# GLA stage: attention scores of each 128-token tile and the scaled copies of q and k that feed them

A Trainium2 kernel in raw Bass, reviewed for correctness before it was run.

## The reference

~~~python
import jax, jax.numpy as jnp
from jax import lax
import numpy as np
D_MODEL = 1024
BATCH = 1
SEQ = 2048
DEPTH = 1
NORM_EPS = 1e-6
D_MIX = 2 * D_MODEL
GLA_HEADS = 4
GLA_DK = D_MODEL // (2 * GLA_HEADS)
GLA_DV = D_MODEL // GLA_HEADS
GLA_KEY = GLA_HEADS * GLA_DK
GLA_VAL = GLA_HEADS * GLA_DV
GLA_GATE_RANK = 16
GLA_TAU = 16.0
GLA_CHUNK = 64
SSD_INNER = D_MIX - GLA_VAL
SSD_HEAD_DIM = 64
SSD_HEADS = SSD_INNER // SSD_HEAD_DIM
SSD_GROUPS = 2
SSD_STATE = 128
SSD_CONV = 4
SSD_CHUNK = 128
SSD_CONV_DIM = SSD_INNER + 2 * SSD_GROUPS * SSD_STATE
PROJ_SIZES = (GLA_KEY, GLA_KEY, GLA_VAL, GLA_VAL, GLA_GATE_RANK,
              SSD_INNER, SSD_CONV_DIM, SSD_HEADS)
D_PROJ = sum(PROJ_SIZES)
PROJ_SPLITS = tuple(sum(PROJ_SIZES[:i + 1]) for i in range(len(PROJ_SIZES) - 1))
kernel_name = "hybrid_gla_ssd_parallel_heads"
def rms_norm(x, w, eps=NORM_EPS):
    xf = x.astype(jnp.float32)
    y = xf * lax.rsqrt(jnp.mean(xf * xf, axis=-1, keepdims=True) + eps)
    return (y * w.astype(jnp.float32)).astype(x.dtype)
def causal_depthwise_conv(u, w, b):
    out = lax.conv_general_dilated(
        u, w[:, None, :], window_strides=(1,), padding=[(w.shape[0] - 1, 0)],
        dimension_numbers=('NWC', 'WIO', 'NWC'), feature_group_count=u.shape[-1])
    return out + b
def gla_chunked(q, k, v, log_a):
    Bsz, T, H, K = q.shape
    V = v.shape[-1]
    C = GLA_CHUNK
    N = T // C
    q, k, log_a = [t.reshape(Bsz, N, C, H, K) for t in (q, k, log_a)]
    v = v.reshape(Bsz, N, C, H, V)
    b = jnp.cumsum(log_a, axis=2)
    b_last = b[:, :, -1:]
    q_dec = q * jnp.exp(b)
    k_dec = k * jnp.exp(-b)
    k_end = k * jnp.exp(b_last - b)
    causal = jnp.tril(jnp.ones((C, C), dtype=bool))
    att = jnp.einsum('bnihk,bnjhk->bnhij', q_dec, k_dec)
    att = jnp.where(causal, att, 0.0)
    o = jnp.einsum('bnhij,bnjhv->bnihv', att, v)
    kv = jnp.einsum('bnjhk,bnjhv->bnhkv', k_end, v)
    decay = jnp.exp(b_last[:, :, 0])
    def step(S, inp):
        kv_n, d_n = inp
        return S * d_n[..., None] + kv_n, S
    S0 = jnp.zeros((Bsz, H, K, V), q.dtype)
    _, S_prev = lax.scan(step, S0, (jnp.moveaxis(kv, 1, 0), jnp.moveaxis(decay, 1, 0)))
    S_prev = jnp.moveaxis(S_prev, 0, 1)
    o = o + jnp.einsum('bnihk,bnhkv->bnihv', q_dec, S_prev)
    return o.reshape(Bsz, T, H, V)
def ssd_chunked(x, dt, A, Bm, Cm):
    Bsz, T, H, P = x.shape
    G, N = Bm.shape[2], Bm.shape[3]
    Hg = H // G
    L = SSD_CHUNK
    nc = T // L
    x = x.reshape(Bsz, nc, L, G, Hg, P)
    dt = dt.reshape(Bsz, nc, L, G, Hg)
    Bm = Bm.reshape(Bsz, nc, L, G, N)
    Cm = Cm.reshape(Bsz, nc, L, G, N)
    a_cum = jnp.cumsum(dt * A.reshape(G, Hg), axis=2)
    causal = jnp.tril(jnp.ones((L, L), dtype=bool))
    seg = a_cum[:, :, :, None] - a_cum[:, :, None]
    decay_ij = jnp.exp(jnp.where(causal[:, :, None, None], seg, -jnp.inf))
    cb = jnp.einsum('bcign,bcjgn->bcijg', Cm, Bm)
    w = cb[..., None] * decay_ij * dt[:, :, None]
    y = jnp.einsum('bcijgh,bcjghp->bcighp', w, x)
    decay_end = jnp.exp(a_cum[:, :, -1:] - a_cum)
    states = jnp.einsum('bcjgn,bcjghp->bcghpn', Bm, (decay_end * dt)[..., None] * x)
    chunk_decay = jnp.exp(a_cum[:, :, -1])
    def step(S, inp):
        st, d = inp
        return S * d[..., None, None] + st, S
    S0 = jnp.zeros((Bsz, G, Hg, P, N), x.dtype)
    _, S_prev = lax.scan(step, S0, (jnp.moveaxis(states, 1, 0), jnp.moveaxis(chunk_decay, 1, 0)))
    S_prev = jnp.moveaxis(S_prev, 0, 1)
    y = y + jnp.einsum('bcign,bcghpn,bcigh->bcighp', Cm, S_prev, jnp.exp(a_cum))
    return y.reshape(Bsz, T, H, P)
def setup_inputs(seed: int = 0) -> dict:
    key = jax.random.key(seed)
    ks = jax.random.split(key, 20)
    f32 = jnp.float32
    nrm = lambda k, shape, s: jax.random.normal(k, shape, f32) * s
    dt0 = jnp.exp(jax.random.uniform(ks[10], (DEPTH, SSD_HEADS), f32,
                                     np.log(1e-3).astype(np.float32), np.log(1e-1).astype(np.float32)))
    return {
        "x": nrm(ks[0], (BATCH, SEQ, D_MODEL), 1.0),
        "c": nrm(ks[1], (BATCH, D_MODEL), 1.0),
        "ada_w": nrm(ks[2], (DEPTH, D_MODEL, 3 * D_MODEL), D_MODEL ** -0.5),
        "ada_b": nrm(ks[3], (DEPTH, 3 * D_MODEL), 0.01),
        "pre_norm_w": 1.0 + nrm(ks[4], (DEPTH, D_MODEL), 0.1),
        "w_in": nrm(ks[5], (DEPTH, D_MODEL, D_PROJ), D_MODEL ** -0.5),
        "gla_gate_w2": nrm(ks[6], (DEPTH, GLA_GATE_RANK, GLA_KEY), GLA_GATE_RANK ** -0.5),
        "gla_gate_b": nrm(ks[7], (DEPTH, GLA_KEY), 0.1),
        "gla_norm_w": 1.0 + nrm(ks[8], (DEPTH, GLA_DV), 0.1),
        "conv_w": nrm(ks[9], (DEPTH, SSD_CONV, SSD_CONV_DIM), SSD_CONV ** -0.5),
        "conv_b": nrm(ks[11], (DEPTH, SSD_CONV_DIM), 0.01),
        "dt_bias": dt0 + jnp.log(-jnp.expm1(-dt0)),
        "a_log": jnp.log(jax.random.uniform(ks[12], (DEPTH, SSD_HEADS), f32, 1.0, 16.0)),
        "d_skip": 1.0 + nrm(ks[13], (DEPTH, SSD_HEADS), 0.1),
        "ssd_norm_w": 1.0 + nrm(ks[14], (DEPTH, SSD_INNER), 0.1),
        "w_out": nrm(ks[15], (DEPTH, D_MIX, D_MODEL), D_MIX ** -0.5),
        "post_norm_w": 1.0 + nrm(ks[16], (DEPTH, D_MODEL), 0.1),
    }
def reference(x, c, ada_w, ada_b, pre_norm_w, w_in, gla_gate_w2, gla_gate_b, gla_norm_w,
              conv_w, conv_b, dt_bias, a_log, d_skip, ssd_norm_w, w_out, post_norm_w):
    f32 = jnp.float32
    Bsz, T, _ = x.shape
    c_act = jax.nn.silu(c)
    for i in range(DEPTH):
        ada = c_act @ ada_w[i] + ada_b[i]
        shift, scale, gate = jnp.split(ada, 3, axis=-1)
        h = rms_norm(x, pre_norm_w[i]) * (1.0 + scale[:, None]) + shift[:, None]
        proj = h @ w_in[i]
        q, k, v, g, gate_lr, z, xbc, dt_raw = jnp.split(proj, PROJ_SPLITS, axis=-1)
        qh = q.reshape(Bsz, T, GLA_HEADS, GLA_DK).astype(f32) * (GLA_DK ** -0.5)
        kh = k.reshape(Bsz, T, GLA_HEADS, GLA_DK).astype(f32)
        vh = v.reshape(Bsz, T, GLA_HEADS, GLA_DV).astype(f32)
        log_a = jax.nn.log_sigmoid((gate_lr @ gla_gate_w2[i] + gla_gate_b[i]).astype(f32)) / GLA_TAU
        o = gla_chunked(qh, kh, vh, log_a.reshape(Bsz, T, GLA_HEADS, GLA_DK))
        o = rms_norm(o, gla_norm_w[i]).astype(x.dtype).reshape(Bsz, T, GLA_VAL)
        o = o * jax.nn.silu(g)
        xbc = jax.nn.silu(causal_depthwise_conv(xbc, conv_w[i], conv_b[i]))
        xs, Bm, Cm = jnp.split(xbc, [SSD_INNER, SSD_INNER + SSD_GROUPS * SSD_STATE], axis=-1)
        dt = jax.nn.softplus(dt_raw.astype(f32) + dt_bias[i].astype(f32))
        A = -jnp.exp(a_log[i].astype(f32))
        xs_h = xs.reshape(Bsz, T, SSD_HEADS, SSD_HEAD_DIM).astype(f32)
        y = ssd_chunked(xs_h, dt, A,
                        Bm.reshape(Bsz, T, SSD_GROUPS, SSD_STATE).astype(f32),
                        Cm.reshape(Bsz, T, SSD_GROUPS, SSD_STATE).astype(f32))
        y = y + d_skip[i].astype(f32)[:, None] * xs_h
        y = y.reshape(Bsz, T, SSD_INNER).astype(x.dtype) * jax.nn.silu(z)
        y = rms_norm(y.reshape(Bsz, T, SSD_GROUPS, SSD_INNER // SSD_GROUPS),
                     ssd_norm_w[i].reshape(SSD_GROUPS, SSD_INNER // SSD_GROUPS))
        y = y.reshape(Bsz, T, SSD_INNER)
        mixed = jnp.concatenate([o, y], axis=-1) @ w_out[i]
        x = x + gate[:, None] * rms_norm(mixed, post_norm_w[i])
    return x
_drawn_inputs = setup_inputs
def setup_inputs(seed=0):
    import zlib
    import numpy as np
    out = dict(_drawn_inputs(seed))
    spreads = {}
    factors = {'ada_b': 4.112, 'conv_b': 8.0, 'd_skip': 20.717}
    for name, (base, spread) in spreads.items():
        noise = np.random.default_rng([zlib.crc32(name.encode()), seed]).standard_normal(out[name].shape)
        drawn = base * np.exp(spread * noise) if base else spread * noise
        out[name] = __import__('jax').numpy.asarray(drawn.astype(out[name].dtype))
    for name, factor in factors.items():
        out[name] = (out[name] * factor).astype(out[name].dtype)
    return out
~~~

## The kernel before

This version passed the check below.

Parts that the change does not touch are left out, as marked.

~~~python
from contextlib import ExitStack
import concourse.bass as bass
from concourse import mybir
F32 = mybir.dt.float32
F32R = mybir.dt.float32r
I32 = mybir.dt.int32
ALU = mybir.AluOpType
ACT = mybir.ActivationFunctionType
P = 128
HI, LO = 0, 1
PASSES = ((HI, HI), (HI, LO), (LO, HI))
EPS = 1e-6
def wait(eng, sem, count):
    if not isinstance(count, int) or count > 0:
        eng.wait_ge(sem, count)
def build(nc, x, c, ada_w, ada_b, pre_norm_w, w_in, gla_gate_w2, gla_gate_b, gla_norm_w, conv_w, conv_b,
          dt_bias, a_log, d_skip, ssd_norm_w, w_out, post_norm_w, out):
    _, T, D = x.shape
    KT = D // P
    RANK, KEY = gla_gate_w2.shape[1:]
    DK = P
    GH = KEY // DK
    DV = gla_norm_w.shape[1]
    VAL = GH * DV
    SH = dt_bias.shape[1]
    SP_ = ssd_norm_w.shape[1] // SH
    INNER = SH * SP_
    TAPS, CONV = conv_w.shape[1:]
    NS = P
    G = (CONV - INNER) // (2 * NS)
    HG = SH // G
    GW = INNER // G
    XT = GW // P
    FT = (VAL + INNER) // P
    CH = 64
    assert DK ** -0.5 * (2 * DK) ** 0.5 > 1 and DV == 2 * P and D == 1024 and SH == RANK == 16
    CQ, CK, CV = 0, KEY, 2 * KEY
    CG = CV + VAL
    CR = CG + VAL
    CZ = CR + RANK
    CX = CZ + INNER
    CD = CX + CONV
    B1 = 512
    NB = T // B1
    TB = B1 // P
# ... lines 46 to 49 left out
    h_d = nc.dram_tensor("h", (NB, P, KT, B1), F32, kind="Internal").ap()
    ac_d = nc.dram_tensor("step_sums", (SH, T), F32, kind="Internal").ap()
    gate_d = nc.dram_tensor("gate_row", (1, D), F32, kind="Internal").ap()
    y_d = nc.dram_tensor("mixed_in", (NB2, P, FT, B2), F32, kind="Internal").ap()
    with ExitStack() as whole:
        ps = whole.enter_context(nc.psum_tensor("ps", [P, 8, 512], F32))
        ident = whole.enter_context(nc.sbuf_tensor("ident", [P, P], F32))
        with ExitStack() as parts:
            tok = parts.enter_context(nc.sbuf_tensor("tok", [P, T // P, 4, SH], F32))
            conv_col = parts.enter_context(nc.sbuf_tensor("conv_col", [P, TAPS, CONV // P], F32))
            convb_col = parts.enter_context(nc.sbuf_tensor("convb_col", [P, CONV // P], F32))
            d_row = parts.enter_context(nc.sbuf_tensor("d_row", [P, SH], F32))
            ssd_norm_col = parts.enter_context(nc.sbuf_tensor("ssd_norm_col", [P, G * XT], F32))
            with (nc.sbuf_tensor("causal", [P, P], F32) as causal,
                  nc.sbuf_tensor("keep_row", [P, B1], F32) as keep_row,
                  nc.sbuf_tensor("code", [RANK, T], F32) as code):
                prologue(nc, x, c, ada_w, ada_b, pre_norm_w, w_rows, dt_bias, a_log, post_norm_w, ps, ident, causal,
                         gate_d, keep_row, tok, code, h_d, ac_d, T, D, KT, SH, RANK, CR, CD, B1, NB, TB)
                gla(nc, w_rows, gla_gate_w2, gla_gate_b, gla_norm_w, ps, ident, causal, keep_row, code, h_d, y_d,
                    conv_w, conv_b, d_skip, ssd_norm_w, conv_col, convb_col, d_row, ssd_norm_col, KT, GH, DK, DV,
                    RANK, TAPS, CQ, CK, CV, CG, CH, B1, NB, TB, B2)
            ssd(nc, w_rows, conv_col, convb_col, d_row, ssd_norm_col, ps, ident, tok, h_d, ac_d, y_d, T, KT, G, HG, GW,
                XT, NS, SP_, INNER, VAL, TAPS, CZ, CX, B2, TB2)
        project_out(nc, x, w_out, out, ps, gate_d, y_d, D, FT, NB2, B2, TB2)
def prologue(nc, x, c, ada_w, ada_b, pre_norm_w, w_rows, dt_bias, a_log, post_norm_w, ps, ident, causal, gate_d,
             keep_row, tok, code, h_d, ac_d, T, D, KT, SH, RANK, CR, CD, B1, NB, TB):
    R0 = 32
    RS = slice(R0, R0 + SH)
    TURN, PACK, ROWS, GATE = 0, 3, 4, 5
    CODES = (2, 7)
    with ExitStack() as ctx:
        def sb(name, shape, dt=F32):
            return ctx.enter_context(nc.sbuf_tensor(name, shape, dt))
        def sem(name):
            return ctx.enter_context(nc.semaphore(name))
# ... lines 85 to 136 left out
        with nc.Block() as block:
# ... lines 138 to 205 left out
            def _(act):
                def square(b, t):
                    if t == 0:
                        act.wait_ge(x_loaded[b], 16)
                    wait(act, ms_ready, b * TB + t)
                    act.activation(squares[:, :], x_sb[:, b, t, :], ACT.Square, scale=1.0 / 32.0,
                                   accum_out=ms[:, b, t:t + 1]).then_inc(ms_ready, 1)
                def soft_sizes(b):
# ... lines 214 to 216 left out
                    act.wait_ge(dsoft_step, b * 3 + 1)
                    act.activation(dsoft[RS, :], dsoft[RS, :], ACT.Exp, scale=-1.0).then_inc(dsoft_step, 1)
                    act.wait_ge(dsoft_step, b * 3 + 2)
                    act.activation(dsoft[RS, :], dsoft[RS, :], ACT.Ln, bias=1.0).then_inc(dsoft_step, 1)
                def size_exps(b):
                    act.wait_ge(acum_ready, b + 1)
                    wait(act, packed, b)
                    act.activation(pack[RS, 2, :], pack[RS, 1, :], ACT.Exp).then_inc(pack_ready, 1)
                    act.wait_ge(dlast_ready, b + 1)
                    act.activation(pack[RS, 3, :], dlast[RS, :], ACT.Exp).then_inc(pack_ready, 1)
                def step(m, par, rnd, more):
                    wait(act, h_stored[par], rnd * 32)
                    for k in range(KT):
                        if k % 2 == 0:
                            act.wait_ge(turned, m * KT + k + 1)
                            wait_h(act, m, k - 2) if k >= 2 else wait(act, even_ready, m * (KT // 2))
                            act.activation(hf[:, par, k, :], ps[:, TURN + k % 2, :], ACT.Identity,
                                           scale=gain[:, k:k + 1], bias=mod[:, k:k + 1]).then_inc(even_ready, 1)
                        if k % 2 == 1 and m + 2 < NB:
                            square(m + 2, k // 2)
# ... lines 237 to 240 left out
                    if m == 0:
                        act.wait_ge(loads, 32)
                        act.activation(aexp[RS, :], alog[RS, :], ACT.Exp).then_inc(a_ready, 1)
                    act.wait_ge(codes_done, m + 1)
                    act.activation(code[:, bass.ds(m * B1, B1)], ps[0:RANK, CODES[par], :], ACT.Copy).then_inc(code_ready, 1)
# ... lines 246 to 262 left out
            def _(dve):
                def normed(b, tiles):
                    dve.wait_ge(rstd_ready, b + 1)
                    for t in tiles:
                        dve.tensor_scalar(x_sb[:, b, t, :], x_sb[:, b, t, :], rstd[:, b, t:t + 1], None,
                                          ALU.mult).then_inc(xn_ready, 1)
                def sizes(b):
                    if b == 0:
                        dve.wait_ge(a_ready, 1)
                        dve.wait_ge(loads, 32)
                        dve.tensor_scalar(alog[RS, :], aexp[RS, :], -1.0, None, ALU.mult).then_inc(a_ready, 1)
                        dve.wait_ge(a_ready, 2)
                    dve.wait_ge(dsoft_step, b * 3 + 3)
# ... lines 276 to 278 left out
                    dve.wait_ge(dt_ready, b + 1)
                    dve.tensor_scalar(dta[RS, :], pack[RS, 0, :], alog[RS, :], None, ALU.mult).then_inc(dta_ready, 1)
                    dve.wait_ge(dta_ready, b + 1)
                    wait(dve, acum_stored, b * 16)
                    dve.tensor_tensor_scan(pack[RS, 1, :], keep_row[RS, :], dta[RS, :], 0.0, ALU.mult,
                                           ALU.add).then_inc(acum_ready, 1)
                    dve.wait_ge(acum_ready, b + 1)
# ... lines 286 to 294 left out
                def step(m, par, rnd, more):
                    wait(dve, h_stored[par], rnd * 32)
                    for k in range(1, KT, 2):
                        dve.wait_ge(turned, m * KT + k + 1)
                        wait_h(dve, m, k - 2) if k >= 2 else wait(dve, odd_ready, m * (KT // 2))
                        dve.tensor_scalar(hf[:, par, k, :], ps[:, TURN + k % 2, :], gain[:, k:k + 1],
                                          mod[:, k:k + 1], ALU.mult, ALU.add).then_inc(odd_ready, 1)
                        if k == 1 and more:
                            normed(m + 1, range(TB // 2))
# ... lines 304 to 319 left out
                dve.scalar_tensor_tensor(out=gain[:, :], in0=mod[:, KT:2 * KT], scalar=1.0, in1=pre_col[:, :],
                                         op0=ALU.add, op1=ALU.mult).then_inc(gain_ready, 1)
                dve.wait_ge(gain_ready, 1)
                dve.wait_ge(consts_ready, 9)
# ... lines 324 to 330 left out
                dve.wait_ge(gate_ready, 1)
                dve.tensor_tensor(gate_row[:, :], gate_row[:, :], post_row, ALU.mult).then_inc(gate_ready, 1)
                keep_sizes(NB - 1)
            @block.tensor
# ... lines 335 to 390 left out
def gla(nc, w_rows, gla_gate_w2, gla_gate_b, gla_norm_w, ps, ident, causal, keep_row, code, h_d, y_d, conv_w, conv_b,
        d_skip, ssd_norm_w, conv_col, convb_col, d_row, ssd_norm_col, KT, GH, DK, DV, RANK, TAPS, CQ, CK, CV, CG,
        CH, B1, NB, TB, B2):
    U = 6
    UQ, UK, UG, UV = 0, 1, 2, 4
    TAU = 16.0
    PROJ, KTURN, AT, O, KV, OT, GATE = 0, 2, 3, 4, 5, 6, 7
    QK = 2
    QS = KT // QK
    with ExitStack() as ctx:
        def sb(name, shape, dt=F32):
            return ctx.enter_context(nc.sbuf_tensor(name, shape, dt))
        def sem(name):
            return ctx.enter_context(nc.semaphore(name))
# ... lines 405 to 407 left out
        w_raw = sb("b_w_raw", [P, 2, KT, P])
        h_raw = sb("b_h_raw", [P, 2, QK, B1])
        w2 = sb("b_w2", [RANK, GH * DK])
        gb = sb("b_gb", [P, GH])
        w2_h = sb("b_w2_h", [RANK, DK])
        gb_h = sb("b_gb_h", [P, 1])
        xg = sb("b_xg", [P, B1])
        soft = sb("b_soft", [P, B1])
        sums = sb("b_sums", [P, B1])
        qk = sb("b_qk", [P, 2, B1])
        gz = sb("b_gz", [P, 2, 2, B1])
        v = sb("b_v", [P, 2, TB, DV])
        e_all = sb("b_e_all", [P, B1])
        e_mid = sb("b_e_mid", [P, B1])
        e_end = sb("b_e_end", [P, B1])
        e_q2 = sb("b_e_q2", [P, TB, CH])
        e_k1 = sb("b_e_k1", [P, TB, CH])
        q_all = sb("b_q_all", [P, B1])
        q_2 = sb("b_q_2", [P, TB, CH])
        k_1 = sb("b_k_1", [P, TB, P])
        k_mid = sb("b_k_mid", [P, B1])
        k_end = sb("b_k_end", [P, B1])
        dec = sb("b_dec", [P, TB])
        k_tok = sb("b_k_tok", [P, DK])
        att = sb("b_att", [P, P])
        state = sb("b_state", [P, DV])
        squares = sb("b_squares", [P, DV])
        ms = sb("b_ms", [P, 1])
        mse = sb("b_mse", [P, 1])
        rstd = sb("b_rstd", [P, 1])
        neg_half = sb("b_neg_half", [P, 1])
        o_n = sb("b_o_n", [P, DV])
        norm_col = sb("b_norm_col", [P, 2])
        y = sb("b_y", [P, 2, B1])
        h_loaded = [sem(f"b_h_loaded{i}") for i in range(2)]
        h_hi = sem("b_h_hi"); h_ready = sem("b_h_ready")
        small_loaded = sem("b_small_loaded"); w2_ready = sem("b_w2_ready"); gates_done = sem("b_gates_done")
        xg_ready = sem("b_xg_ready"); soft_step = sem("b_soft_step"); loga_ready = sem("b_loga_ready")
        sums_ready = sem("b_sums_ready")
        raw_loaded = [sem(f"b_raw_loaded{i}") for i in range(2)]
        passed = sem("b_passed")
        cols_loaded = sem("b_cols_loaded"); consts_ready = sem("b_consts")
        w_hi = sem("b_w_hi"); w_ready = sem("b_w_ready"); unit_done = sem("b_unit_done"); unit_out = sem("b_unit_out")
        gsilu = sem("b_gsilu"); q2_ready = sem("b_q2_ready"); d_ready = sem("b_d_ready"); exps_ready = sem("b_exps_ready"); prod_ready = sem("b_prod_ready")
        kt_done = sem("b_kt_done"); kt_ready = sem("b_kt_ready"); att_done = sem("b_att_done"); att_ready = sem("b_att_ready")
        o_done = sem("b_o_done"); kv_done = sem("b_kv_done"); state_ready = sem("b_state_ready")
        ms_ready = sem("b_ms_ready"); mse_ready = sem("b_mse_ready"); rstd_ready = sem("b_rstd_ready")
        on_ready = sem("b_on_ready"); ot_done = sem("b_ot_done"); y_ready = sem("b_y_ready"); y_stored = sem("b_y_stored")
        STEPS = GH * NB
        H_SLOTS = (5, 6, 8, 10)
        W_SLOTS = tuple(2 * u + 3 for u in range(UV))
        V_SLOTS = (1, 3)
        AHEAD = 3
        def part(u, p):
            return w[:, u, :, p, :] if u < UV else w_v[:, :, p, (u - UV) * P:(u - UV + 1) * P]
        def column(h, u):
            return (CQ + h * DK, CK + h * DK, CG + h * DV, CG + h * DV + P, CV + h * DV, CV + h * DV + P)[u]
        with nc.Block() as block:
            @block.sync
# ... lines 467 to 488 left out
                                if s == NB - 1:
                                    for u in ((0, 1), (), (2,), (3, 4, 5))[q]:
                                        load_w(h + 1, u)
                        if s > 0:
                            store_y(n - 1, h, s - 1)
                        elif not isinstance(h, int) or h > 0:
                            store_y(n - 1, h - 1, NB - 1)
                head(0, False)
                with sp.Fori(1, GH - 1) as h:
                    head(h, False)
                head(GH - 1, True)
                store_y(STEPS - 1, GH - 1, NB - 1)
                sp.wait_ge(y_stored, 32 * STEPS)
            @block.gpsimd
            def _(pool):
                pool.memset(k_1[:, :, :], 0.0).then_inc(consts_ready, 1)
                pool.memset(att[:, :], 0.0).then_inc(consts_ready, 1)
                pool.memset(neg_half[:, :], -0.5).then_inc(consts_ready, 1)
                pool.wait_ge(consts_ready, 3)
                pool.dma_start(w2[:, :], gla_gate_w2[0]).then_inc(small_loaded, 16)
                pool.dma_start(gb[:, :], gla_gate_b[0].rearrange("(h p) -> p h", p=P), allow_slow_non_contiguous=True).then_inc(small_loaded, 16)
                pool.dma_start(norm_col[:, :], gla_norm_w[0].rearrange("(k p) -> p k", p=P), allow_slow_non_contiguous=True).then_inc(small_loaded, 16)
                def rstd_of(r, t):
                    m = r * TB + t
                    pool.wait_ge(ms_ready, m + 1)
                    pool.sem_inc(passed, 1)
                    pool.tensor_scalar(mse[:, :], ms[:, :], EPS, None, ALU.add).then_inc(mse_ready, 1)
                    pool.wait_ge(mse_ready, m + 1)
                    wait(pool, on_ready, m)
                    pool.tensor_tensor(rstd[:, :], mse[:, :], neg_half[:, :], ALU.pow).then_inc(rstd_ready, 1)
                for t in range(TAPS):
                    pool.dma_start(conv_col[:, t, :], conv_w[0, t].rearrange("(k p) -> p k", p=P), allow_slow_non_contiguous=True).then_inc(cols_loaded, 16)
                pool.dma_start(convb_col[:, :], conv_b[0].rearrange("(k p) -> p k", p=P), allow_slow_non_contiguous=True).then_inc(cols_loaded, 16)
                pool.dma_start(d_row[:, :], d_skip[0].partition_broadcast(P)).then_inc(cols_loaded, 16)
# ... lines 523 to 530 left out
            def _(act):
# ... lines 532 to 539 left out
                def soft_gate(n):
# ... lines 541 to 545 left out
                    act.wait_ge(soft_step, n * 3 + 1)
                    act.activation(soft[:, :], soft[:, :], ACT.Exp, scale=-1.0).then_inc(soft_step, 1)
                    act.wait_ge(soft_step, n * 3 + 2)
                    act.activation(soft[:, :], soft[:, :], ACT.Ln, bias=1.0).then_inc(soft_step, 1)
                def evacuate(n, u, par):
                    act.wait_ge(unit_done, n * U + u + 1)
                    if u in (UQ, UK):
                        wait(act, prod_ready, n)
                        dst = qk[:, u - UQ, :]
                    elif u in (UG, UG + 1):
                        wait(act, y_ready, (n - 1) * TB)
                        dst = gz[:, par, u - UG, :]
                    else:
                        wait(act, kv_done, (n - 1) * TB)
                        dst = v[:, par, (u - UV) * 2:(u - UV) * 2 + 2, :].rearrange("p t n -> p (t n)")
                    act.activation(dst, ps[:, PROJ + u % 2, :], ACT.Copy).then_inc(unit_out, 1)
                def exps(n):
                    act.wait_ge(d_ready, n + 1)
                    cb = sums[:, :].rearrange("p (t n) -> p t n", n=P)
                    act.activation(e_k1[:, :, :], cb[:, :, 0:CH], ACT.Exp, scale=-1.0 / TAU)
                    act.activation(e_all[:, :], sums[:, :], ACT.Exp, scale=1.0 / TAU)
                    mid = e_mid[:, :].rearrange("p (t n) -> p t n", n=P)
                    act.activation(e_q2[:, :, :], mid[:, :, CH:P], ACT.Exp, scale=-1.0 / TAU).then_inc(q2_ready, 1)
                    act.wait_ge(q2_ready, n + 1)
                    act.activation(e_mid[:, :], e_mid[:, :], ACT.Exp, scale=1.0 / TAU)
                    act.activation(e_end[:, :], e_end[:, :], ACT.Exp, scale=1.0 / TAU).then_inc(exps_ready, 1)
                def silu_gate(n, par):
                    act.wait_ge(unit_out, n * U + UG + 2)
                    act.activation(gz[:, par], gz[:, par], ACT.Silu).then_inc(gsilu, 1)
                def kt_copy(r, t):
                    m = r * TB + t
                    act.wait_ge(kt_done, m + 1)
                    wait(act, kv_done, m)
                    act.activation(k_tok[:, :], ps[:, KTURN, 0:DK], ACT.Copy).then_inc(kt_ready, 1)
                def normed(r, t):
                    m = r * TB + t
                    act.wait_ge(o_done, m + 1)
                    wait(act, mse_ready, m)
                    wait(act, ms_ready, m)
                    act.activation(squares[:, :], ps[:, O, 0:DV], ACT.Square, scale=1.0 / 16.0,
                                   accum_out=ms[:, :]).then_inc(ms_ready, 1)
                    act.wait_ge(rstd_ready, m + 1)
                    wait(act, ot_done, m)
                    act.activation(o_n[:, :], ps[:, O, 0:DV], ACT.Copy, scale=rstd[:, :]).then_inc(on_ready, 1)
                def step(n, h, s, first, last):
                    par = s % 2
# ... lines 592 to 630 left out
            def _(dve):
# ... lines 632 to 645 left out
                def gate_sums(n):
# ... lines 647 to 649 left out
                    dve.wait_ge(loga_ready, n + 1)
                    wait(dve, exps_ready, n)
                    dve.tensor_tensor_scan(sums[:, :], keep_row[:, :], xg[:, :], 0.0, ALU.mult,
                                           ALU.add).then_inc(sums_ready, 1)
                def differences(n):
                    dve.wait_ge(sums_ready, n + 1)
                    wait(dve, prod_ready, n)
                    cb = sums[:, :].rearrange("p (t n) -> p t n", n=P)
                    dve.tensor_tensor(e_mid[:, :].rearrange("p (t n) -> p t n", n=P),
                                      cb[:, :, CH - 1:CH].broadcast_to([P, TB, P]), cb, ALU.subtract)
                    dve.tensor_tensor(e_end[:, :].rearrange("p (t n) -> p t n", n=P),
                                      cb[:, :, P - 1:P].broadcast_to([P, TB, P]), cb, ALU.subtract).then_inc(d_ready, 1)
                def products(n):
                    dve.wait_ge(unit_out, n * U + UK + 1)
                    dve.wait_ge(exps_ready, n + 1)
                    wait(dve, kv_done, n * TB)
                    wait(dve, state_ready, n * TB)
                    q3, k3 = (qk[:, i, :].rearrange("p (t n) -> p t n", n=P) for i in range(2))
                    scale = DK ** -0.5
                    dve.scalar_tensor_tensor(out=q_all[:, :], in0=qk[:, 0, :], scalar=scale, in1=e_all[:, :],
                                             op0=ALU.mult, op1=ALU.mult)
                    dve.scalar_tensor_tensor(out=q_2[:, :, :], in0=q3[:, :, CH:P], scalar=scale, in1=e_q2[:, :, :],
                                             op0=ALU.mult, op1=ALU.mult)
                    dve.tensor_tensor(k_1[:, :, 0:CH], k3[:, :, 0:CH], e_k1[:, :, :], ALU.mult)
                    dve.tensor_tensor(k_mid[:, :], qk[:, 1, :], e_mid[:, :], ALU.mult)
                    dve.tensor_tensor(k_end[:, :], qk[:, 1, :], e_end[:, :], ALU.mult)
                    dve.tensor_copy(dec[:, :], e_all[:, :].rearrange("p (t n) -> p t n", n=P)[:, :, P - 1]).then_inc(prod_ready, 1)
                def mask_att(r, t):
                    m = r * TB + t
                    dve.wait_ge(att_done, m + 1)
                    wait(dve, o_done, m)
                    dve.sem_inc(passed, 1)
                    dve.copy_predicated(att[:, :], causal[:, :].bitcast(I32), ps[:, AT, 0:P]).then_inc(att_ready, 1)
                def update_state(r, t, fresh):
                    m = r * TB + t
                    dve.wait_ge(kv_done, m + 1)
                    dve.wait_ge(prod_ready, r + 1)
                    if fresh:
                        dve.tensor_copy(state[:, :], ps[:, KV, 0:DV]).then_inc(state_ready, 1)
                    else:
                        dve.wait_ge(state_ready, m)
                        dve.scalar_tensor_tensor(out=state[:, :], in0=state[:, :], scalar=dec[:, t:t + 1],
                                                 in1=ps[:, KV, 0:DV], op0=ALU.mult, op1=ALU.add).then_inc(state_ready, 1)
                def gated(r, t, par):
                    m = r * TB + t
                    dve.wait_ge(ot_done, m + 1)
                    if t == 0:
                        dve.wait_ge(gsilu, r + 1)
                        wait(dve, y_stored, r * 32)
                    for f in range(2):
                        last = dve.scalar_tensor_tensor(
                            out=y[:, f, t * P:(t + 1) * P], in0=ps[:, OT, f * P:(f + 1) * P], scalar=norm_col[:, f:f + 1],
                            in1=gz[:, par, f, t * P:(t + 1) * P], op0=ALU.mult, op1=ALU.mult)
                    last.then_inc(y_ready, 1)
                def step(n, h, s, first, last):
# ... lines 705 to 717 left out
                            differences(n)
                        if i % 2 == 1 and first and i // 2 + AHEAD < U:
                            w_low(0, i // 2 + AHEAD)
                        if i in V_SLOTS and s == 0 and not first:
                            w_low(h, UV + V_SLOTS.index(i))
                        if i == 9 and s == NB - 1 and not last:
                            head_gate(h + 1)
                        if i in H_SLOTS and not last:
                            h_low(n + 1, H_SLOTS.index(i), (s + 1) % 2)
                        if i in W_SLOTS and s == NB - 1 and not last:
                            w_low(h + 1, W_SLOTS.index(i))
                for q in range(QS):
                    if q < AHEAD:
                        w_low(0, q)
                    h_low(0, q, 0)
                dve.wait_ge(consts_ready, 3)
                dve.wait_ge(small_loaded, 48)
                head_gate(0)
                step(0, 0, 0, True, False)
                for s in range(1, NB):
                    step(s, 0, s, False, False)
                with dve.Fori(1, GH - 1) as h:
                    for s in range(NB):
                        step(h * NB + s, h, s, False, False)
                for s in range(NB):
                    step(STEPS - NB + s, GH - 1, s, False, s == NB - 1)
                mask_att(STEPS - 1, 0)
                for t in range(TB):
                    if t < TB - 1:
                        mask_att(STEPS - 1, t + 1)
                    update_state(STEPS - 1, t, False)
# ... lines 749 to 752 left out
            def _(pe):
# ... lines 754 to 766 left out
                        for k in range(KT):
                            for i, (a, b) in enumerate(PASSES):
                                mm = pe.matmul(ps[:, PROJ + u % 2, half * DV:(half + 1) * DV],
                                               hl[:, par, k, a, t * P:(t + 1) * P], w_v[:, k, b, :],
                                               start=(k == 0 and i == 0), stop=(k == KT - 1 and i == 2))
                    if half == 1:
                        mm.then_inc(unit_done, 1)
                def scores(r, t):
                    m = r * TB + t
                    if t == 0:
                        pe.wait_ge(prod_ready, r + 1)
                    wait(pe, kt_ready, m)
                    cols = slice(t * P, (t + 1) * P)
                    pe.transpose(ps[:, KTURN, 0:DK], k_end[:, cols], ident[:, :]).then_inc(kt_done, 1)
                    wait(pe, att_ready, m)
                    pe.matmul(ps[:, AT, 0:CH], k_1[:, t, :], q_all[:, t * P:t * P + CH], start=True, stop=True)
                    pe.matmul(ps[:, AT, CH:P], k_mid[:, cols], q_2[:, t, :], start=True, stop=True).then_inc(att_done, 1)
                def outputs(r, t, fresh, par):
                    m = r * TB + t
                    wait(pe, on_ready, m)
                    pe.wait_ge(att_ready, m + 1)
                    pe.wait_ge(kt_ready, m + 1)
                    if t == 0:
                        pe.wait_ge(unit_out, r * U + U)
                    mm = pe.matmul(ps[:, O, 0:DV], att[:, :], v[:, par, t, :], start=True, stop=fresh)
                    if not fresh:
                        pe.wait_ge(state_ready, m)
                        mm = pe.matmul(ps[:, O, 0:DV], q_all[:, t * P:(t + 1) * P], state[:, :], start=False, stop=True)
                    mm.then_inc(o_done, 1)
                    wait(pe, state_ready, m)
                    pe.matmul(ps[:, KV, 0:DV], k_tok[:, :], v[:, par, t, :], start=True, stop=True).then_inc(kv_done, 1)
                def turn(r, t):
# ... lines 799 to 838 left out
def ssd(nc, w_rows, conv_col, convb_col, d_row, norm_col, ps, ident, tok, h_d, ac_d, y_d, T, KT, G, HG, GW, XT, NS,
        SP_, INNER, VAL, TAPS, CZ, CX, B2, TB2):
    UB, UC, UX, UZ = 0, 1, 2, 2 + XT
    UCONV, U = UZ, UZ + XT
    UP = UZ + TB2
    S = T // B2
    HIST = TAPS - 1
    PROJ, X, BC, Y, YI, ST, YT = 0, 2, 3, 4, 5, 6, 7
    QS = 4
    QK = KT // QS
    with ExitStack() as ctx:
        def sb(name, shape, dt=F32):
            return ctx.enter_context(nc.sbuf_tensor(name, shape, dt))
        def sem(name):
            return ctx.enter_context(nc.semaphore(name))
# ... lines 854 to 898 left out
        AHEAD = 4
        H_SLOTS = (1, 2, 4, 5)
# ... lines 901 to 910 left out
        with nc.Block() as block:
# ... lines 912 to 965 left out
            def _(pool):
# ... lines 967 to 972 left out
                def ends(r, g, b, t):
# ... lines 974 to 977 left out
                    pool.tensor_tensor(xend[:, :, :], xdt[:, :, :], end.unsqueeze(2).broadcast_to([P, HG, SP_]),
                                       ALU.mult).then_inc(xend_ready, 1)
                def decay_state(r, g, t):
                    m = r * TB2 + t
                    pool.wait_ge(decay_ready, r + 1)
                    pool.wait_ge(state_ready, m + g + 1)
                    pool.tensor_tensor(decayed[:, :, :], state[:, :, :], chunk[:, :, t:t + 1].broadcast_to([P, HG, SP_]),
                                       ALU.mult).then_inc(decayed_ready, 1)
                def skip(r, t):
                    m = r * TB2 + t
# ... lines 988 to 1010 left out
            def _(act):
# ... lines 1012 to 1019 left out
                def evacuate(n, g, u, par):
                    act.wait_ge(unit_done, n * UP + u + 1)
                    if u < UCONV:
# ... lines 1023 to 1026 left out
                        act.activation(acc[:, u, :], ps[:, PROJ + u % 2, 0:B2], ACT.Identity,
                                       scale=conv_col[:, HIST, ch:ch + 1], bias=convb_col[:, ch:ch + 1]
                                       ).then_inc(unit_out, 1)
                    else:
# ... lines 1031 to 1036 left out
                def decays(n):
                    act.wait_ge(seg_ready, n + 1)
                    wait(act, decayed_ready, n * TB2)
                    act.activation(chunk[:, :, :], ac[:, :, P - 1:B2:P], ACT.Exp)
                    act.activation(decay[:, :, :], decay[:, :, :], ACT.Exp).then_inc(decay_ready, 1)
                def square(r, t):
                    m = r * TB2 + t
                    act.wait_ge(gated_ready, m + 1)
                    wait(act, mse_ready, m)
                    wait(act, ms_ready, m)
                    act.activation(squares[:, :], yt[:, t, :], ACT.Square, scale=GW ** -0.5,
                                   accum_out=ms[:, t:t + 1]).then_inc(ms_ready, 1)
                def normed(r, t):
                    m = r * TB2 + t
                    act.wait_ge(rstd_ready, m + 1)
                    wait(act, turned, m)
                    act.activation(yn[:, :], yt[:, t, :], ACT.Copy, scale=rstd[:, t:t + 1]).then_inc(yn_ready, 1)
                def weighted(r, g, t):
                    m = r * TB2 + t
# ... lines 1056 to 1058 left out
                    for f in range(XT):
                        k = g * XT + f
                        last = act.activation(y[:, f, t * P:(t + 1) * P], ps[:, YT, f * P:(f + 1) * P], ACT.Copy,
                                              scale=norm_col[:, k:k + 1])
                    last.then_inc(y_ready, 1)
                def step(n, g, par, rg, first, last, tail):
# ... lines 1065 to 1105 left out
            def _(dve):
# ... lines 1107 to 1115 left out
                def per_head(b, t, q, g):
                    cols = tok[:, bass.ds(b * TB2 + t, 1), q, g * HG:(g + 1) * HG].rearrange("p a h -> p (a h)")
                    return cols.unsqueeze(2).broadcast_to([P, HG, SP_])
                def bank(b):
                    return ps[:, b, :].rearrange("p (h w) -> p h w", w=SP_)
                def convolve(n, g, u):
                    dve.wait_ge(unit_out, n * UP + u + 1)
                    ch = channel(g, u)
                    for k in range(HIST):
                        op = dve.scalar_tensor_tensor(out=acc[:, u, :], in0=before[:, u, k:k + B2],
                                                      scalar=conv_col[:, k, ch:ch + 1], in1=acc[:, u, :],
                                                      op0=ALU.mult, op1=ALU.add)
                        if k < HIST - 1:
                            op.then_inc(conv_step, 1)
# ... lines 1130 to 1137 left out
                def tile_in(r, g, b, t):
# ... lines 1139 to 1141 left out
                    wait(dve, xend_ready, m)
                    dve.tensor_tensor(xdt[:, :, :], bank(X), per_head(b, t, 0, g), ALU.mult).then_inc(xdt_ready, 1)
                    wait(dve, skip_ready, m)
                    skips = d_row[:, g * HG:(g + 1) * HG].unsqueeze(2).broadcast_to([P, HG, SP_])
                    dve.tensor_tensor(xd[:, :, :], bank(X), skips, ALU.mult).then_inc(xd_ready, 1)
                    dve.wait_ge(bc_done, m + 1)
                    dve.wait_ge(decay_ready, r + 1)
# ... lines 1149 to 1156 left out
                def tile_out(r, g, b, t, par):
                    m = r * TB2 + t
                    dve.wait_ge(yi_done, m + 1)
                    wait(dve, yt_ready, m)
                    dve.tensor_tensor(yi[:, :, :], bank(YI), per_head(b, t, 2, g), ALU.mult).then_inc(yi_ready, 1)
                    dve.wait_ge(st_done, m + 1)
                    dve.wait_ge(decayed_ready, m + 1)
# ... lines 1164 to 1170 left out
                    dve.wait_ge(unit_out, r * UP + UP)
                    dve.tensor_tensor(yt[:, t, :], yt[:, t, :], z[:, par, t, :], ALU.mult).then_inc(gated_ready, 1)
                def segments(n, g, b):
                    dve.wait_ge(ac_loaded, n * 16 + 16)
# ... lines 1175 to 1299 left out
def project_out(nc, x, w_out, out, ps, gate_d, y_d, D, FT, NB2, B2, TB2):
    HALVES = D // 512
    FQ = FT // 4
    FIRST_SLOTS = (0, FQ - 2, 2 * FQ - 2, 3 * FQ - 2)
    with ExitStack() as ctx:
        def sb(name, shape, dt=F32):
            return ctx.enter_context(nc.sbuf_tensor(name, shape, dt))
        def sem(name):
            return ctx.enter_context(nc.semaphore(name))
# ... lines 1309 to 1328 left out
        with nc.Block() as block:
# ... lines 1330 to 1385 left out
            def _(act):
# ... lines 1387 to 1396 left out
                def square(m, t):
# ... lines 1398 to 1400 left out
                    act.activation(squares[:, :], ps[:, 2 * t:2 * t + 2, :].rearrange("p a n -> p (a n)"), ACT.Square,
                                   scale=1.0 / 32.0, accum_out=ms[:, :]).then_inc(ms_ready, 1)
                for f in range(FT):
                    act.wait_ge(raw_loaded[f % 2], (f // 2 + 1) * 16)
# ... lines 1405 to 1418 left out
            def _(dve):
# ... lines 1420 to 1428 left out
                def finish(b, t):
# ... lines 1430 to 1432 left out
                    dve.scalar_tensor_tensor(out=scaled[:, :], in0=ps[:, 2 * t:2 * t + 2, :].rearrange("p a n -> p (a n)"),
                                             scalar=rstd[:, :], in1=gate_row[:, :], op0=ALU.mult,
                                             op1=ALU.mult).then_inc(scaled_ready, 1)
                    dve.wait_ge(scaled_ready, m + 1)
                    dve.wait_ge(x_loaded[t], b * 16 + 16)
# ... lines 1438 to 1478 left out
_INS = ["x", "c", "ada_w", "ada_b", "pre_norm_w", "w_in", "gla_gate_w2", "gla_gate_b", "gla_norm_w", "conv_w", "conv_b",
        "dt_bias", "a_log", "d_skip", "ssd_norm_w", "w_out", "post_norm_w"]
def kernel(**inputs):
# ... lines 1482 to 1486 left out
    for name in _INS:
        a = np.ascontiguousarray(inputs[name])
        arrays[f"in_{name}"] = a
        args.append(nc.dram_tensor(f"in_{name}", a.shape, mybir.dt.from_np(a.dtype), kind="ExternalInput").ap())
    shape = inputs["x"].shape
    args.append(nc.dram_tensor("out", shape, F32, kind="ExternalOutput").ap())
# ... lines 1493 to 1495 left out
~~~

## The change

Each 128-token tile built its score matrix from two matmuls, one per half of the query columns, with separate scaled copies of q and k for each half. The change scales both operands about the tile's middle token: keys by `exp(b_mid - b_j)` and queries by `exp(b_i - b_mid)`. One 128 by 128 matmul of `k_mid` and `q_mid` then gives all the scores. This removes `k_1`, `q_2`, `e_k1` and `e_q2`, one activation, one vector product, one matmul and one memset, and the causal mask still drops the lower part.

~~~diff
--- before.py
+++ after.py
@@ -419,13 +419,11 @@
         v = sb("b_v", [P, 2, TB, DV])
         e_all = sb("b_e_all", [P, B1])
         e_mid = sb("b_e_mid", [P, B1])
         e_end = sb("b_e_end", [P, B1])
-        e_q2 = sb("b_e_q2", [P, TB, CH])
-        e_k1 = sb("b_e_k1", [P, TB, CH])
+        e_qmid = sb("b_e_qmid", [P, B1])
         q_all = sb("b_q_all", [P, B1])
-        q_2 = sb("b_q_2", [P, TB, CH])
-        k_1 = sb("b_k_1", [P, TB, P])
+        q_mid = sb("b_q_mid", [P, B1])
         k_mid = sb("b_k_mid", [P, B1])
         k_end = sb("b_k_end", [P, B1])
         dec = sb("b_dec", [P, TB])
         k_tok = sb("b_k_tok", [P, DK])
@@ -447,9 +445,9 @@
         raw_loaded = [sem(f"b_raw_loaded{i}") for i in range(2)]
         passed = sem("b_passed")
         cols_loaded = sem("b_cols_loaded"); consts_ready = sem("b_consts")
         w_hi = sem("b_w_hi"); w_ready = sem("b_w_ready"); unit_done = sem("b_unit_done"); unit_out = sem("b_unit_out")
-        gsilu = sem("b_gsilu"); q2_ready = sem("b_q2_ready"); d_ready = sem("b_d_ready"); exps_ready = sem("b_exps_ready"); prod_ready = sem("b_prod_ready")
+        gsilu = sem("b_gsilu"); qmid_ready = sem("b_qmid_ready"); d_ready = sem("b_d_ready"); exps_ready = sem("b_exps_ready"); prod_ready = sem("b_prod_ready")
         kt_done = sem("b_kt_done"); kt_ready = sem("b_kt_ready"); att_done = sem("b_att_done"); att_ready = sem("b_att_ready")
         o_done = sem("b_o_done"); kv_done = sem("b_kv_done"); state_ready = sem("b_state_ready")
         ms_ready = sem("b_ms_ready"); mse_ready = sem("b_mse_ready"); rstd_ready = sem("b_rstd_ready")
         on_ready = sem("b_on_ready"); ot_done = sem("b_ot_done"); y_ready = sem("b_y_ready"); y_stored = sem("b_y_stored")
@@ -500,12 +498,11 @@
                 store_y(STEPS - 1, GH - 1, NB - 1)
                 sp.wait_ge(y_stored, 32 * STEPS)
             @block.gpsimd
             def _(pool):
-                pool.memset(k_1[:, :, :], 0.0).then_inc(consts_ready, 1)
                 pool.memset(att[:, :], 0.0).then_inc(consts_ready, 1)
                 pool.memset(neg_half[:, :], -0.5).then_inc(consts_ready, 1)
-                pool.wait_ge(consts_ready, 3)
+                pool.wait_ge(consts_ready, 2)
                 pool.dma_start(w2[:, :], gla_gate_w2[0]).then_inc(small_loaded, 16)
                 pool.dma_start(gb[:, :], gla_gate_b[0].rearrange("(h p) -> p h", p=P), allow_slow_non_contiguous=True).then_inc(small_loaded, 16)
                 pool.dma_start(norm_col[:, :], gla_norm_w[0].rearrange("(k p) -> p k", p=P), allow_slow_non_contiguous=True).then_inc(small_loaded, 16)
                 def rstd_of(r, t):
@@ -560,14 +557,11 @@
                         dst = v[:, par, (u - UV) * 2:(u - UV) * 2 + 2, :].rearrange("p t n -> p (t n)")
                     act.activation(dst, ps[:, PROJ + u % 2, :], ACT.Copy).then_inc(unit_out, 1)
                 def exps(n):
                     act.wait_ge(d_ready, n + 1)
-                    cb = sums[:, :].rearrange("p (t n) -> p t n", n=P)
-                    act.activation(e_k1[:, :, :], cb[:, :, 0:CH], ACT.Exp, scale=-1.0 / TAU)
                     act.activation(e_all[:, :], sums[:, :], ACT.Exp, scale=1.0 / TAU)
-                    mid = e_mid[:, :].rearrange("p (t n) -> p t n", n=P)
-                    act.activation(e_q2[:, :, :], mid[:, :, CH:P], ACT.Exp, scale=-1.0 / TAU).then_inc(q2_ready, 1)
-                    act.wait_ge(q2_ready, n + 1)
+                    act.activation(e_qmid[:, :], e_mid[:, :], ACT.Exp, scale=-1.0 / TAU).then_inc(qmid_ready, 1)
+                    act.wait_ge(qmid_ready, n + 1)
                     act.activation(e_mid[:, :], e_mid[:, :], ACT.Exp, scale=1.0 / TAU)
                     act.activation(e_end[:, :], e_end[:, :], ACT.Exp, scale=1.0 / TAU).then_inc(exps_ready, 1)
                 def silu_gate(n, par):
                     act.wait_ge(unit_out, n * U + UG + 2)
@@ -663,15 +657,13 @@
                     dve.wait_ge(unit_out, n * U + UK + 1)
                     dve.wait_ge(exps_ready, n + 1)
                     wait(dve, kv_done, n * TB)
                     wait(dve, state_ready, n * TB)
-                    q3, k3 = (qk[:, i, :].rearrange("p (t n) -> p t n", n=P) for i in range(2))
                     scale = DK ** -0.5
                     dve.scalar_tensor_tensor(out=q_all[:, :], in0=qk[:, 0, :], scalar=scale, in1=e_all[:, :],
                                              op0=ALU.mult, op1=ALU.mult)
-                    dve.scalar_tensor_tensor(out=q_2[:, :, :], in0=q3[:, :, CH:P], scalar=scale, in1=e_q2[:, :, :],
+                    dve.scalar_tensor_tensor(out=q_mid[:, :], in0=qk[:, 0, :], scalar=scale, in1=e_qmid[:, :],
                                              op0=ALU.mult, op1=ALU.mult)
-                    dve.tensor_tensor(k_1[:, :, 0:CH], k3[:, :, 0:CH], e_k1[:, :, :], ALU.mult)
                     dve.tensor_tensor(k_mid[:, :], qk[:, 1, :], e_mid[:, :], ALU.mult)
                     dve.tensor_tensor(k_end[:, :], qk[:, 1, :], e_end[:, :], ALU.mult)
                     dve.tensor_copy(dec[:, :], e_all[:, :].rearrange("p (t n) -> p t n", n=P)[:, :, P - 1]).then_inc(prod_ready, 1)
                 def mask_att(r, t):
@@ -729,9 +721,9 @@
                 for q in range(QS):
                     if q < AHEAD:
                         w_low(0, q)
                     h_low(0, q, 0)
-                dve.wait_ge(consts_ready, 3)
+                dve.wait_ge(consts_ready, 2)
                 dve.wait_ge(small_loaded, 48)
                 head_gate(0)
                 step(0, 0, 0, True, False)
                 for s in range(1, NB):
@@ -778,10 +770,9 @@
                     wait(pe, kt_ready, m)
                     cols = slice(t * P, (t + 1) * P)
                     pe.transpose(ps[:, KTURN, 0:DK], k_end[:, cols], ident[:, :]).then_inc(kt_done, 1)
                     wait(pe, att_ready, m)
-                    pe.matmul(ps[:, AT, 0:CH], k_1[:, t, :], q_all[:, t * P:t * P + CH], start=True, stop=True)
-                    pe.matmul(ps[:, AT, CH:P], k_mid[:, cols], q_2[:, t, :], start=True, stop=True).then_inc(att_done, 1)
+                    pe.matmul(ps[:, AT, 0:P], k_mid[:, cols], q_mid[:, cols], start=True, stop=True).then_inc(att_done, 1)
                 def outputs(r, t, fresh, par):
                     m = r * TB + t
                     wait(pe, on_ready, m)
                     pe.wait_ge(att_ready, m + 1)
~~~

## The check

The check is the build for the chip, then a run in the instruction-level simulator with its race detector on. The run must end, and the outputs must be finite and agree with the reference within bounds. The ways it can end:

A. it passes
B. a data race: two accesses to the same memory (SBUF, PSUM or DRAM) that nothing orders, a PSUM bank conflict among them
C. a semaphore race: a wait that different increments can meet, or an increment or clear that is not ordered with a wait and can change what the wait sees
D. deadlock or hang: instructions wait on each other for ever, whether the build finds the cycle, the simulator stops, or the run times out
E. NaN or inf turns up in an output or on the way
F. wrong values: finite, but they differ from the reference by more than the check allows
G. a read of memory that was never written or still holds another tile's data, or an access out of bounds
H. the build refuses the kernel: no space, an operand or instruction that the hardware rules do not allow, or a check of the builder such as low-precision accumulation
I. the chip stops the program with an error

## The review, before the run

**Algebra.** `e_mid` starts as `sums[CH-1] - sums`. `scale=1.0 / TAU` gives `exp(b_mid - b_j)`, and `scale=-1.0 / TAU` into `e_qmid` gives `exp(b_i - b_mid)`. Their product is `exp(b_i - b_j)` for every pair, which the two old matmuls also gave. `DK ** -0.5` is still applied once, in `q_mid`. `q_all` is kept for the state term and still uses `e_all`.

**Layout.** `k_mid[:, cols]` is stationary and `q_mid[:, cols]` moving, so the output is [key, query], as before. `cols` is 128 wide inside B1 = 512. The output is 128 fp32 columns of bank 3, written whole under `start=True`.

**Mask.** Keys 64..127 against queries 0..63 used to be exact zeros, because `k_1` was zero there. They now hold finite values and must be dropped by `copy_predicated(att, causal, ...)`. That needs `causal` to be the full 128 by 128 triangle. Its construction is not shown, but the name, the shape and its use over both diagonal halves imply it. Unselected `att` entries keep the zero from `pool.memset(att[:, :], 0.0)`.

**Range.** `e_qmid` on the first half spans at most 63 steps, about the range `e_k1` had. `e_mid` is unchanged. Only the masked corner is larger, at `exp(|b_127 - b_0|)`. The mean decay is near 0.06 per step, and an extreme channel near 0.25, so the exponent is at most about 32 against fp32's limit of about 88. Operands stay plain fp32, and kept entries have the same relative accuracy.

**In-place `e_mid` on ScalarE.** `e_qmid` reads all of `e_mid`, which is then overwritten. The read increments `qmid_ready`, and `act.wait_ge(qmid_ready, n + 1)` precedes the overwrite. There is one increment per `exps(n)`, so the count matches, dynamic head loop included.

**`e_qmid` reuse.** `products(n)` reads it after `exps_ready >= n + 1`. `exps(n+1)` waits for `d_ready >= n + 2`. That follows `differences(n+1)`, which waits for `prod_ready >= n + 1`. Safe.

**`q_mid` reuse.** VectorE rewrites it after `wait(dve, kv_done, n * TB)`. TensorE issues each tile's scores before its KV matmul, so every earlier score read has finished. `scores` waits for `prod_ready >= r + 1` at t = 0, and that increment is on the last instruction of `products`. This is the protection `q_2` had.

**`sums` reuse.** `e_all` is now the first reader on ScalarE. `gate_sums` still waits for `exps_ready >= n` before rewriting, and the `exps_ready` increment sits on the last activation, after that read.

**Bank AT.** TensorE writes after `att_ready >= m`, and VectorE reads after `att_done >= m + 1`. There is still one `att_done` per tile, now on the only matmul.

**`consts_ready`.** The increments fall from three to two (`att`, `neg_half`). Both visible waits, on the Pool queue and on VectorE, were lowered to 2. A wait for 3 in omitted code would hang, but ScalarE and TensorE use these constants only through later semaphores. The prologue's `consts_ready` with 9 is a separate semaphore.

**Removed names and space.** All visible uses of `k_1`, `q_2`, `e_k1`, `e_q2`, `q2_ready`, `q3` and `k3` are gone. Per partition 5 KiB is freed (1 + 1 + 1 + 2) and 4 KiB added. The semaphore count is unchanged.

**Uninitialised reads.** `e_qmid` and `q_mid` are written over all 512 columns before use. No zero padding is needed.

The place that deserves the least trust is the masked lower-left corner of the score matrix, where the old zeros are gone and `causal` alone must exclude the values.

A 92%, B 1%, C 1%, D 2%, E 1%, F 2%, G 0.4%, H 0.5%, I 0.1%

Forecast: A

## The result

The version passed the check.

## Why

The build and the simulated run passed, so the outputs met the bounds and the race detector raised nothing. The reasons below come from reading the code. No variant with a part removed is shown, so every slip named here is not run.

**Scores.** `e_mid` starts as the tile's `sums[CH - 1]` minus `sums`. Its exponential with `scale=1.0 / TAU` scales keys, and the one with `scale=-1.0 / TAU` scales queries. The middle term cancels in the product, which leaves `exp(b_i - b_j)`. Feeding the new matmul `q_all` in place of `q_mid` would leave an extra `exp(b_mid)` per key channel and give wrong scores.

**The corner that was zero.** Keys 64..127 against queries 0..63 were zero through the memset half of `k_1`. They are now nonzero. `dve.copy_predicated(att[:, :], causal[:, :].bitcast(I32), ps[:, AT, 0:P])` must leave them out, so `att` keeps its zeros from `pool.memset(att[:, :], 0.0)`. A mask that dropped entries only inside the two diagonal blocks would have let future keys into the output. The construction of `causal` is in lines left out. The pass is consistent with a full triangle.

**Overwriting `e_mid` in place.** `e_qmid` must be taken from the differences before `e_mid` becomes an exponential. `act.wait_ge(qmid_ready, n + 1)` stands between them, with one increment per call. Swapping the two activations would compute `exp` of an `exp`.

**`e_qmid` used again.** `exps(n + 1)` waits for `d_ready` at n + 2. That increment comes from `differences(n + 1)`, which waits for `prod_ready` at n + 1. The `prod_ready` increment is on the last instruction of `products(n)`, after the read of `e_qmid`.

**`q_mid` used again.** `products(n)` holds `wait(dve, kv_done, n * TB)`. In `outputs`, the KV matmul of tile m comes after `pe.wait_ge(att_ready, m + 1)`. That in turn needs `att_done` at m + 1, the completion of the matmul that read `q_mid`. All four tiles of the earlier step are therefore finished.

**Counts.** `consts_ready` now gets two increments, from `att` and `neg_half`. Both waits printed in `gla` ask for 2; either one left at 3 would never be met. `att_done` still rises once per tile, so `dve.wait_ge(att_done, m + 1)` keeps its meaning.

**Bank and space.** The single matmul writes columns 0..127 of bank AT, all that `mask_att` reads, with `start=True, stop=True`, so no partial sum stays open there. Five KiB per partition goes (`k_1` 2, the other three 1 each) and four comes back (`e_qmid` and `q_mid`, 2 each).

**Range.** The corner's exponent spans up to 127 steps. It reaches fp32's limit of about 88 only if the decay averages about 0.69 per step. `log_a` is a log-sigmoid divided by 16, so that would need log-sigmoid values averaging near -11. The run shows that its inputs caused no failure. It does not show the margin, nor what gate inputs with stronger decay would do. It also does not show how much time the change saves.

## On a chip

The scores rest, as before, on the product of two table-evaluated exponentials whose large parts cancel; the Trainium skill's page "ScalarE: Activation LUTs" reports measured `exp` errors of up to 165 ULP for inputs from 1 to 2, and nothing shown says whether the simulator reproduces them. The ordering rests on semaphore waits visible in the code and, as before, on ScalarE and VectorE finishing their own instructions in order where one increment covers several, so no new dependence on timing is apparent. A chip run is not shown.

## The review in hindsight

The forecast was right. What decided it was following the removed zeros: the review saw that keys 64..127 against queries 0..63 had become nonzero, named `causal` as the only remaining guard, and said that its construction was not visible. It also counted `consts_ready` down to two against both printed waits and traced the reuse of `e_qmid` and `q_mid` to numbered waits.

There are two small flaws. It said that the product is `exp(b_i - b_j)` "for every pair, which the two old matmuls also gave", although the old ones gave zero in that corner, as its own mask paragraph states. The decay figures, "near 0.06 per step" and "near 0.25", come with no derivation. A sturdier form is the threshold: overflow in the corner needs about 88/127, or 0.69, per step. Its argument for `q_mid` from TensorE issue order holds; the `att_ready` wait in `outputs` adds an explicit link.

## What to carry to other kernels

When two half-tile products are merged into one full product, list the outputs that were zero by padding before and find the line that now excludes them. Bound the largest exponent in that region too, even if a mask drops it. When a memset or a producer is deleted, recount every wait on its semaphore, and when a buffer is overwritten in place, check that each new reader of the old contents comes before the overwrite and is waited for.
